# A change to a kernel

A Trainium2 kernel in raw Bass. Each change is traced through the code before it is run; then its result is given, and at the end why.

## The inputs

From the reference program:

~~~python
D_MODEL = 1024
BATCH = 1
SEQ = 1024
DEPTH = 1
GRID_W = 64
NORM_EPS = 1e-6
NEG_INF = -1e30
HY_D = D_MODEL // 4
HY_EMB = 33
HY_BANDS = (HY_EMB - 1) // 2
HY_FFN = 64
HY_MIN_DECAY = math.log(1e-2) / 1.5
HY_MAX_DECAY = math.log(1e-2) / 0.3
RW_N = 64
RW_D = D_MODEL // 2
RW_H = RW_D // RW_N
RW_W_LORA = 64
RW_A_LORA = 64
RW_G_LORA = 128
RW_GN_EPS = 64e-5
NA_HD = 64
NA_D = D_MODEL // 4
NA_H = NA_D // NA_HD
NA_KR = 8
NA_KC = 16
MIX_D = HY_D + RW_D + NA_D
IN_SIZES = (3 * HY_D, 3 * RW_D, RW_G_LORA, 2 * RW_W_LORA, 2 * RW_A_LORA, 3 * NA_D)
IN_D = sum(IN_SIZES)
MOE_GROUPS = 4
MOE_PER_GROUP = 8
MOE_EXPERTS = MOE_GROUPS * MOE_PER_GROUP
MOE_TOPK = 2
MOE_FF = 512
MOE_BLOCK = 256
kernel_name = 'hybrid_hyena_rwkv7_natten_hmoe_encoder'
~~~

The reference program's inputs, by name, type and shape:

~~~text
x: float32 [1, 1024, 1024]
norm1_g: float32 [1, 1024]
w_in: float32 [1, 1024, 3456]
hy_conv_w: float32 [1, 3, 768]
hy_conv_b: float32 [1, 768]
hy_w1: float32 [1, 33, 64]
hy_b1: float32 [1, 64]
hy_w2: float32 [1, 64, 64]
hy_b2: float32 [1, 64]
hy_w3: float32 [1, 64, 64]
hy_b3: float32 [1, 64]
hy_wout: float32 [1, 64, 512]
hy_freq: float32 [1, 64]
hy_skip: float32 [1, 256]
rw_mu: float32 [1, 3, 2, 512]
rw_w0: float32 [1, 2, 512]
rw_w2: float32 [1, 2, 64, 512]
rw_a0: float32 [1, 2, 512]
rw_a2: float32 [1, 2, 64, 512]
rw_kk: float32 [1, 512]
rw_ka: float32 [1, 512]
rw_rk: float32 [1, 8, 64]
rw_g2: float32 [1, 128, 512]
rw_ln_w: float32 [1, 512]
rw_ln_b: float32 [1, 512]
na_rpb: float32 [1, 4, 15, 31]
w_out: float32 [1, 1024, 1024]
norm2_g: float32 [1, 1024]
moe_wg: float32 [1, 1024, 4]
moe_bg: float32 [1, 4]
moe_we: float32 [1, 1024, 32]
moe_be: float32 [1, 32]
moe_w1: float32 [1, 32, 1024, 512]
moe_w3: float32 [1, 32, 1024, 512]
moe_w2: float32 [1, 32, 512, 1024]
norm_f_g: float32 [1024]
~~~

## The kernel

This version passes the check below. Parts that the changes do not touch are left out, as marked.

~~~python
import itertools
import math
import numpy as np
import concourse.bass as bass
from concourse import mybir
from contextlib import ExitStack, contextmanager
class Memory:
    pass
F32 = mybir.dt.float32
F32R = mybir.dt.float32r
I32 = mybir.dt.int32
U32 = mybir.dt.uint32
# ... lines 13 to 16 left out
P = 128
D = 1024
L = 1024
KD = D // P
NT = L // P
HALF = 512
# ... lines 23 to 26 left out
T_G, T_W, T_A, T_Q, T_NK, T_NV = 18, 19, 20, 21, 23, 25
# ... lines 28 to 32 left out
def bcast(ap, n, at=1):
# ... lines 34 to 43 left out
PAIRS = RW_D // P
CH = 64
# ... lines 46 to 52 stand in the diff
ORDER = [T_W, T_A, T_G]
for _p in range(PAIRS):
# ... lines 55 to 57 left out
def front(nc, A, S, sem):
    ctx = ExitStack()
    with ctx:
        sb = lambda n, s, t=F32: ctx.enter_context(nc.sbuf_tensor(n, s, t))
        ps = lambda n, s: ctx.enter_context(nc.psum_tensor(n, s, F32))
        xt = [S.proj[:, t, :] for t in (T_R + 1, T_R + 2, T_K + 1, T_K + 2, T_V + 1, T_Q, T_Q + 1, T_NK)]
        junk, gb = S.proj[:, T_NK + 1, :], S.proj[:, T_NV, :]
# ... lines 65 to 81 left out
        late = S.late
# ... lines 83 to 111 left out
        ep2, en2, ea2, a2 = ([halves[:, 2 * n + j, :] for j in range(2)] for n in range(4))
# ... lines 113 to 125 left out
        a_out, b_out, r_out, k_out = (sem(f"r_{n}_out") for n in ("a", "b", "r", "k"))
        v_out = [sem(f"r_v_out{j}") for j in range(2)]
        unit_done, rest_done = sem("r_unit"), sem("r_rest")
        span = lambda u: (u // 2, u % 2 * HF)
        pcol = lambda pair, c: par[:, pair, c:c + 1]
        with nc.Block() as block:
            @block.sync
            def _(e):
                e.dma_start(S.ident[:, :], A["ident"]).then_inc(g_in, 16)
                e.dma_start(gb, A["norm1_g"].to_broadcast([P, D])).then_inc(g_in, 16)
# ... lines 136 to 147 left out
                def store(u, d, slot, of, out):
                    p, at = span(u)
                    e.dma_start(S.ops[p, d, at // P:at // P + 4, :, slot, :].rearrange("t p c -> p t c"),
                                of.rearrange("p (t c) -> p t c", c=P)).then_inc(out, 16)
# ... lines 152 to 158 left out
                def others(u):
# ... lines 160 to 162 left out
                    for d in range(2):
                        e.wait_ge(ra_done, 2 * u + d + 1)
                        if d == 0:
                            store(u, d, OP_A, ea2[d], a_out)
                        else:
                            p, at = span(u)
                            for c in range(2):
# ... lines 170 to 178 stand in the diff
                        load(t // 2 - 1)
                for to, of in ((pos, "hy_pos"), (w1, "hy_w1"), (w2, "hy_w2"), (w3, "hy_w3"), (fb, "hy_fb"), (wout, "hy_wout")):
                    e.dma_start(to, A[of]).then_inc(fil_in, 16)
# ... lines 182 to 189 left out
                for g in range(2 * CT):
                    if g % 2 == 0 and g // 2 + 3 < CT:
                        load(g // 2 + 3)
                    if g == G0 + 2:
                        e.wait_ge(combined, NT)
                        for n, of in enumerate((fsum, fdif)):
                            e.dma_start(S.filter[:, n, :, :], of).then_inc(f_stored, 16)
# ... lines 197 to 204 left out
                for n, of in enumerate((S.fsum, S.fdif)):
                    e.dma_start(of, S.filter[:, n, :, :]).then_inc(f_back, 16)
                e.wait_ge(f_back, 32)
                e.wait_ge(cu_in, 16)
                for out in v_out:
                    e.wait_ge(out, 16 * UNITS)
            @block.tensor
            def _(e):
# ... lines 213 to 254 left out
                def lora_in(u, s):
                    p, at = span(u)
# ... lines 257 to 266 left out
                def squares_and_gate(u):
                    p, at = span(u)
# ... lines 269 to 277 left out
                    e.matmul(gated[:, :], lw[:, 2, :], S.proj[:, T_G, at:at + HF], start=True, stop=True).then_inc(gate_full, 1)
# ... lines 279 to 289 left out
                def turn_signal(n):
                    c, h = n // 2, n % 2
                    if n == 0:
                        e.wait_ge(bon_free, UNITS)
                        e.wait_ge(gate_free, UNITS)
# ... lines 295 to 333 left out
            def _(e):
# ... lines 335 to 346 left out
                def high(i):
# ... lines 348 to 350 left out
                    e.activation(wh[i % 2][:, :, :], raw(i), ACT.Copy).then_inc(w_high, 1)
                def keep(i):
                    if i == LATE:
                        e.wait_ge(rest_done, UNITS)
                    if i == LATE + 1:
                        e.wait_ge(v_out[0], 16 * UNITS)
                        e.wait_ge(v_out[1], 16 * UNITS)
# ... lines 358 to 364 left out
                    else:
# ... lines 366 to 368 left out
                        e.activation(S.proj[:, t, 0:HALF], pp[i % 2][0][:, :], ACT.Copy).then_inc(kept_a, 1)
                def middle(u):
                    p, at = span(u)
# ... lines 372 to 378 left out
                    e.activation(rr, S.proj[:, T_R + p, at:at + HF], ACT.Identity, scale=pcol(p, C_MID)).then_inc(mid_r, 1)
                    if u >= 1:
                        e.wait_ge(kk_free, u)
                    e.activation(kk, S.proj[:, T_K + p, at:at + HF], ACT.Identity, scale=pcol(p, C_MID + 1)).then_inc(mid_k, 1)
# ... lines 383 to 385 left out
                    e.activation(vv[u % 2], S.proj[:, T_V + p, at:at + HF], ACT.Identity, scale=pcol(p, C_MID + 2)).then_inc(mid_v, 1)
                def sigmoids(u, s):
                    p, at = span(u)
                    for d in range(2):
                        e.wait_ge(z_full, 4 * u + 2 * s + d + 1)
                        if s == 1 and u >= 1:
                            e.wait_ge(b_out, 32 * u)
                        e.activation((sg2, a2)[s][d], zw[d][:, :], ACT.Sigmoid, bias=pcol(p, (W0, A0)[s] + d)).then_inc(sig, 1)
                def key_squares(u):
                    p, at = span(u)
# ... lines 396 to 399 left out
                def key_scales(u):
                    p, at = span(u)
                    e.drain()
                    for d in range(2):
                        e.activation(kd2[d], a2[d], ACT.Identity, scale=pcol(p, C_KA), bias=pcol(p, C_KA1)).then_inc(kaff, 1)
                def exponentials(u):
                    c = DECAY_C
                    if u >= 1:
                        for out in (r_out, k_out):
                            e.wait_ge(out, 32 * u)
                        e.wait_ge(a_out, 48 * u)
                    e.wait_ge(x_done, 2 * u + 1)
                    e.activation(ep2[0], x2[0], ACT.Exp, scale=-c)
                    e.activation(en2[0], x2[0], ACT.Exp, scale=c)
# ... lines 414 to 421 left out
                def gate_copy(u):
                    e.wait_ge(gate_full, u + 1)
                    e.drain()
                    e.activation(x2[1], gated[:, :], ACT.Copy).then_inc(gate_done, 1)
                def gate_out(u):
                    p, at = span(u)
                    if u + 1 < UNITS:
                        e.wait_ge(shifted, 3 * u + 4)
                    e.activation(S.proj[:, T_R + p, at:at + HF], gated[:, :], ACT.Copy, scale=pcol(p, C_LNW)).then_inc(gate_free, 1)
                def scaled_signal(n):
# ... lines 432 to 434 left out
                    if n in (2, 3):
                        e.wait_ge(z_ready, 1)
                    if n == 4:
                        e.wait_ge(r_out, 32 * UNITS)
                        e.wait_ge(k_out, 32 * UNITS)
                    e.activation(conv_to(n), S.proj[:, T_HY + c, :], ACT.Identity, bias=vec[:, c, 3:4],
                                 scale=vec[:, c, 1:2]).then_inc(scaled, 1)
                for t in range(NT):
                    square_x(t)
# ... lines 444 to 502 left out
            def _(e):
# ... lines 504 to 523 left out
                def keep(i):
                    t = ORDER[i]
                    if i == LATE + 1:
                        e.wait_ge(v_out[0], 16 * UNITS)
                        e.wait_ge(v_out[1], 16 * UNITS)
# ... lines 529 to 577 left out
                def shifts(u):
                    p, at = span(u)
# ... lines 580 to 591 left out
                def outputs(u):
                    p, at = span(u)
                    out = S.proj[:, T_K + p, at:at + HF]
                    e.wait_ge(bon_full, u + 1)
                    e.tensor_tensor(out, bonus[:, :], vv[u % 2], ALU.mult).then_inc(bon_free, 1)
                    e.drain()
                    e.wait_ge(gate_done, u + 1)
                    e.scalar_tensor_tensor(out=out, in0=out, scalar=pcol(p, C_LNB), in1=x2[1], op0=ALU.add, op1=ALU.mult
                                           ).then_inc(rest_done, 1)
                def decays(u):
                    p, at = span(u)
# ... lines 603 to 620 left out
                def keys(u):
                    p, at = span(u)
# ... lines 623 to 638 left out
                def products(u):
                    p, at = span(u)
# ... lines 641 to 716 left out
ROWS = L // HD
# ... lines 718 to 721 left out
def mixers(nc, A, S, sem):
    ctx = ExitStack()
    with ctx:
        sb = lambda n, s, t=F32: ctx.enter_context(nc.sbuf_tensor(n, s, t))
# ... lines 726 to 771 left out
        with nc.Block() as block:
# ... lines 773 to 834 left out
            def _(e):
# ... lines 836 to 897 left out
                for r in range(ROWS):
# ... lines 899 to 914 left out
                    for p in range(NPAIR):
                        e.wait_ge(o_kept[p], r + 1)
                        e.transpose(f_ps[p], od[p][:, :], S.ident[:, :]).then_inc(f_full[p], 1)
# ... lines 918 to 921 left out
            def _(e):
# ... lines 923 to 980 left out
                def outputs(r):
                    e.drain()
                    for p in range(NPAIR):
                        e.wait_ge(o_full[p], r + 1)
                        e.tensor_scalar(od[p][0:HD, 0:HD], o_ps[p][0:HD, 0:HD], inv[0:HD, p:p + 1], None, ALU.mult)
                        e.tensor_scalar(od[p][HD:P, HD:P], o_ps[p][HD:P, HD:P], inv[HD:P, p:p + 1], None, ALU.mult
                                        ).then_inc(o_kept[p], 1)
# ... lines 988 to 1016 left out
            def _(e):
                def odd_sums(done, before):
                    for i in range(FH):
                        if before < 8 * i + 4 <= done:
# ... lines 1021 to 1023 left out
                            e.activation(odd[:, 0, :, :], pk[1], ACT.Copy).then_inc(k_odd, 1)
                        if before < 8 * i + 8 <= done:
                            e.wait_ge(z_full, i + 1)
                            e.activation(odd[:, 1, :, :], pzf[1], ACT.Copy).then_inc(z_odd, 1)
# ... lines 1028 to 1032 left out
                for r in range(ROWS):
# ... lines 1034 to 1037 left out
                    for p in range(NPAIR):
                        e.wait_ge(p_turned[p], r + 1)
                        e.activation(pt[p][:, :, :], t_ps[p][:, :, :], ACT.Copy).then_inc(p_kept[p], 1)
                    odd_sums(done_by(r - 1), done_by(r - 2))
LEVELS = 6
BACK = ([(co, i) for co in range(2) for i in range(FH - 1)] + [(co, FH - 1) for co in range(2)]
        + [(co, i) for co in range(2, 2 * HY_C) for i in range(FH)])
# ... lines 1045 to 1052 stand in the diff
def norm_unit(y, d, u):
    g, k = divmod(u, NT // 2)
# ... lines 1055 to 1097 left out
def load_operands(e, S, n):
    p, i = n // NT * GP, n % NT
    for g in range(GP):
        for d in range(2):
            t = i if d == 0 else NT - 1 - i
            e.dma_start(operands(S)[:, g, d, :, :], S.ops[p + g, d, t, :, :, :]).then_inc(S.op_in[g], 16)
def rwkv_scan(nc, A, S, sem):
    ctx = ExitStack()
    with ctx:
        sb = lambda n, s, t=F32: ctx.enter_context(nc.sbuf_tensor(n, s, t))
        ps = lambda n, s: ctx.enter_context(nc.psum_tensor(n, s, F32))
        room = lambda t, n: S.proj[:, t:t + n, :].rearrange("p t c -> p (t c)")
        n_rec = GP * 2 * 2 * SLOTS * CH
# ... lines 1111 to 1118 stand in the diff
        carry = sb("s_carry", [P, PAIRS, 2, NCH])
        al = sb("s_al", [P, LEVELS - 1, 2 * HU, CH])
# ... lines 1121 to 1127 stand in the diff
        stat = sb("s_stat", [P, 2, 2, 8])
        lv = [ps(f"s_lv{k}", [P, 2, HALF]) for k in range(GP)]
# ... lines 1130 to 1136 left out
        pub = [t.rearrange("p (u c) -> p u c", u=HU) for t in w[0:2]]
        mqb = [t.rearrange("p (e c) -> p e c", e=GP * 2) for t in w[0:2]]
        gb = [t.rearrange("p (d k c) -> p d k c", d=2, k=2) for t in w[0:2]]
        trb = [t.rearrange("p (s c) -> p s c", s=4) for t in w[2:4]]
        akvb = wb[0][:, :, 0:HU * CH].rearrange("p d (u c) -> p d u c", u=HU)
        yb = [t[:, 0:GP * 2 * CH].rearrange("p (g d c) -> p g d c", g=GP, d=2) for t in w[2:4]]
        nb = [t[:, GP * 2 * CH:HALF].rearrange("p (g d c) -> p g d c", g=GP, d=2) for t in w[2:4]]
        hs = [slice(0, CH), slice(CH, P)]
        slot = lambda g, h, d, s: rec[g][:, h, d, s * CH:(s + 1) * CH]
        units = [(h, d) for h in range(2) for d in range(2)]
        quarters = ((0, 0), (1, 1), (0, 1), (1, 0))
# ... lines 1148 to 1150 left out
        h1_ready, al_ready, t1_kept = sem("s_h1_ready"), sem("s_al_ready"), sem("s_t1_kept")
        x_full, x_kept, th_full, th_kept = sem("s_x_full"), sem("s_x_kept"), sem("s_th_full"), sem("s_th_kept")
# ... lines 1153 to 1160 stand in the diff
        unit_rows = lambda u: (4 + u if u < 4 else NT + u) + 1
# ... lines 1162 to 1166 left out
        with nc.Block() as block:
            @block.sync
            def _(e):
                e.wait_ge(op_free, 1)
                load_operands(e, S, 1)
                for n in range(STEPS):
                    e.wait_ge(g_kept, n * 2 + 2)
                    e.wait_ge(tm_kept, n * 4 + 4)
# ... lines 1175 to 1181 stand in the diff
                clear_past(e, S)
                for k in range(KD):
                    if k % 4 == 0:
                        e.wait_ge(summed_c, STEPS - 1 + k // 4)
                    e.dma_start(S.proj[:, WO_T + k, :], A["w_out"][:, k, :]).then_inc(S.wo_in[k // 2], 16)
            @block.tensor
            def _(e):
                mm = e.matmul
                def passes(n):
                    if not isinstance(n, int):
                        e.sem_inc(passed, 1)
                def inverse_applied(m):
                    e.wait_ge(hf_kept, m * 2 + 2)
                    e.wait_ge(akv_kept, m + 1)
                    passes(m)
                    for g in range(GP):
# ... lines 1198 to 1213 stand in the diff
                    passes(m)
# ... lines 1215 to 1250 stand in the diff
                            k = c if d == 0 else 1 - c
                            for h in hs:
                                i = mm(nb[k][h, g, d, :], mq[h, k, 2 * g + d, 0:CH], (st, mid)[c][h, g, d, :],
                                       start=False, stop=True, skip_group_check=True)
                    i.then_inc(c_full, 1)
                def outputs_by_state(m):
                    e.wait_ge(c_kept, m * 2 + 3)
                    passes(m)
                    for g in range(GP):
                        for d in range(2):
                            for h, c in quarters:
                                s0 = (st, mid)[c if d == 0 else 1 - c]
                                i = mm(yb[h][hs[c], g, d, :], mq[hs[h], c, 2 * g + d, CH:2 * CH], s0[hs[h], g, d, :],
                                       start=False, stop=True, skip_group_check=True)
# ... lines 1265 to 1289 stand in the diff
                        e.wait_ge(tm_kept, f * 4 + 2)
                    elif back is not None:
# ... lines 1292 to 1309 stand in the diff
                def level_one(n, back):
                    e.wait_ge(t1_kept, n + 1)
                    e.wait_ge(al_ready, n * LEVELS + 2)
                    passes(n)
# ... lines 1314 to 1321 left out
                def level_one_applied(n):
                    for g in range(GP):
# ... lines 1324 to 1327 left out
                        i.then_inc(t_done, 1)
                    for g in range(GP):
                        e.wait_ge(t_done, n * 2 + (g + 1))
                        passes(n)
                        for q, p, c in cells("qpc"):
                            i = mm(us[g][hs[p], c, q, :], xx[hs[c], g, p, q, :], h1[hs[c], g * HU + 2 * q + p, :], start=True, stop=True)
                        i.then_inc(th_full, 1)
# ... lines 1335 to 1341 stand in the diff
                        for q, p, c in cells("qpc" if l % 2 == 0 else "pqc"):
                            r, o = half_and_other(l, q, p)
                            b, k = half_and_other(max(l - 1, 2), q, p)
                            i = mm(xs[g][hs[r], c, o, :], al[hs[c], l - 1, g * HU + 2 * q + p, :], th[hs[c], g, b, 0, k, :],
# ... lines 1346 to 1363 left out
                def step(n, back, front):
                    def inside(l):
                        if l == 1:
# ... lines 1367 to 1374 stand in the diff
                            if front is not None:
                                products(front, 0, back)
                        if l == 4 and front is not None:
                            products(front, 1, back)
# ... lines 1379 to 1401 left out
                def first(f):
                    products(f, 0, None)
                    products(f, 1, None)
                    turn(f, 0, None)
# ... lines 1406 to 1414 stand in the diff
                    outputs_by_state(m)
# ... lines 1416 to 1420 left out
                step(STEPS - 1, STEPS - 2, None)
# ... lines 1422 to 1427 stand in the diff
                        i = e.tensor_tensor(mq[:, c, :, :], mqb[c][:, :, :],
                                            ir[m % 2][:, c, :, :, :].rearrange("p e q c -> p e (q c)"), ALU.add)
                    i.then_inc(mq_kept, 1)
                def states(m, c):
                    e.wait_ge(c_full, m * 2 + (c + 1))
                    if c == 1:
                        e.wait_ge(st_kept, m + 1)
                    p, i = m // NT * GP, m % NT
                    for d in range(2):
                        k = c if d == 0 else 1 - c
                        s = e.tensor_tensor((mid, following)[c][:, :, d, :], nb[k][:, :, d, :],
                                            carry[:, p:p + GP, d, 2 * i + c].unsqueeze(2).to_broadcast([P, GP, CH]),
                                            ALU.mult)
                    s.then_inc(c_kept, 1)
# ... lines 1442 to 1456 stand in the diff
                    e.transpose(t1[:, :, :].rearrange("p u c -> p (u c)"), h1[:, :, :].rearrange("p u c -> p (u c)")
                                ).then_inc(t1_kept, 1)
                def step(n, back, front):
                    for l in range(1, LEVELS):
                        for g in range(GP):
# ... lines 1462 to 1467 stand in the diff
                            maps(back)
# ... lines 1469 to 1486 left out
                def first(f):
                    products(f, 0)
                    products(f, 1)
                    turned_kept(f, 0)
                    turned_kept(f, 1)
                    blocks(f)
# ... lines 1493 to 1498 stand in the diff
                    unit_variance(e, y, stat, NORM_UNITS - 2, (u_squared, NORM_UNITS - 1), u_eps)
# ... lines 1500 to 1507 left out
                e.sem_inc(c_kept, 1)
                e.sem_inc(st_kept, 1)
                e.wait_ge(eyes_ready, 1)
                steps(first, step, last)
# ... lines 1512 to 1520 stand in the diff
                    yt = y.rearrange("p d (a i) c -> p a i d c", i=NT)
                    for h in range(2):
                        o = e.activation(yt[:, p * GP:(p + 1) * GP, TILE_ORDER.index(i), :, hs[h]], yb[h][:, :, :, :], ACT.Copy)
                    o.then_inc(y_kept, 1)
                    e.wait_ge(c_kept, m * 2 + 3)
# ... lines 1526 to 1532 stand in the diff
                    e.activation(ir[j][:, :, :, 1, :].rearrange("p c e t -> p e c t"),
                                 op[:, :, :, OP_R, :].rearrange("p g d (c t) -> p (g d) c t", c=2), ACT.Copy
                                 ).then_inc(op_free, 1)
                def a_k_v(f):
                    e.wait_ge(akv_full, f + 1)
                    for g in range(GP):
                        i = e.activation(rec[g][:, :, :, 0:CH].rearrange("p h d c -> p d h c"), akvb[:, :, 2 * g:2 * g + 2, :], ACT.Copy)
                    i.then_inc(akv_kept, 1)
# ... lines 1541 to 1544 left out
                def step(n, back, front):
                    if back is not None:
                        inverse_applied(back)
                    for l in range(1, LEVELS):
# ... lines 1549 to 1552 left out
                        if l < LEVELS - 1:
                            for g in range(GP):
                                e.wait_ge(th_full, n * 10 + (2 * (l - 1) + g + 1))
                                e.activation(th[:, g, :, :, :, :].rearrange("p b k q c -> p b (k q c)"), both[g], ACT.Copy
                                             ).then_inc(th_kept, 1)
                        if l == 4 and front is not None:
# ... lines 1559 to 1572 stand in the diff
                    outputs(m)
                    unit_root(e, stat, NORM_UNITS - 2, (u_eps, NORM_UNITS - 1), u_root)
# ... lines 1575 to 1581 left out
                e.activation(eyes[:, :, :], bcast(eye[:, :], HU), ACT.Copy).then_inc(eyes_ready, 1)
                steps(first, step, last)
            @block.gpsimd
            def _(e):
# ... lines 1586 to 1592 stand in the diff
                            e.wait_ge(th_full, before * 10 + 2)
                        e.tensor_tensor(hh, ab, bcast(level[:, 0, :], HU), ALU.mult)
                        e.drain()
# ... lines 1596 to 1602 stand in the diff
                        e.tensor_tensor(al[:, l - 1, :, :], ab, bcast(level[:, l, :], 2 * HU), ALU.mult).then_inc(al_ready, 1)
                def unit(u):
# ... lines 1605 to 1618 left out
FF = 512
# ... lines 1620 to 1623 left out
def output_and_router(nc, A, S, sem, w_in):
    ctx = ExitStack()
    with ctx:
        sb = lambda n, s, t=F32: ctx.enter_context(nc.sbuf_tensor(n, s, t))
# ... lines 1628 to 1631 left out
        gb = sb("o_g", [P, D])
# ... lines 1633 to 1638 left out
        at = lambda n, s, t: nc.alloc_sbuf_tensor_at(n, s, F32R, offset=S.proj_at + t * L * 4)
# ... lines 1640 to 1669 left out
        room, xg = expert_room(S), expert_rows_room(S)
        with nc.Block() as block:
            @block.sync
            def _(e):
                e.dma_start(wr[:, :, :], A["w_router"]).then_inc(par_in, 16)
                e.dma_start(br[:, :], A["b_router"].to_broadcast([P, NL])).then_inc(par_in, 16)
                e.dma_start(gb[:, :], A["norm2_g"].to_broadcast([P, D])).then_inc(par_in, 16)
# ... lines 1677 to 1708 left out
            def _(e):
# ... lines 1710 to 1774 left out
                e.matmul(ptot, tri[:, 1, :], sofar[:, NT, :], start=False, stop=True, skip_group_check=True).then_inc(ids_full, 1)
# ... lines 1776 to 1936 left out
def load_matrix(e, A, room, n, j, which, done):
    of = A[("moe_w1", "moe_w3", "moe_w2")[n]]
    e.dma_start(room[n][j], of[ds(which, 1), :, :, :].rearrange("o p k c -> (o p) k c")).then_inc(done, 16)
def experts(nc, A, S, sem, w_in):
    ctx = ExitStack()
    with ctx:
        sb = lambda n, s, t=F32: ctx.enter_context(nc.sbuf_tensor(n, s, t))
# ... lines 1944 to 1946 left out
        act, at = S.proj[:, 26, 0:FF], S.proj[:, 26, FF:2 * FF].rearrange("p (k c) -> p k c", c=P)
# ... lines 1948 to 1955 left out
        py = [ps(f"e_py{j}", [P, HALF]) for j in range(2)]
# ... lines 1957 to 1961 left out
        stepped, passed = sem("e_stepped"), sem("e_passed")
        NP = EXPERTS // 2
        Q, ROWS = EXPERTS, 2 * NT
# ... lines 1965 to 1968 left out
        base, slot, beyond_at, is_over = (sb(f"q_{n}", [P, ROWS]) for n in ("base", "slot", "beyond", "is_over"))
# ... lines 1970 to 2317 left out
def combine(nc, A, S, sem, out):
    ctx = ExitStack()
    with ctx:
        sb = lambda n, s, t=F32: ctx.enter_context(nc.sbuf_tensor(n, s, t))
        ps = lambda n, s: ctx.enter_context(nc.psum_tensor(n, s, F32))
        gb = S.proj[:, 8, :]
# ... lines 2324 to 2334 left out
        with nc.Block() as block:
# ... lines 2336 to 2361 left out
            def _(e):
# ... lines 2363 to 2370 left out
                for t in range(NT):
# ... lines 2372 to 2378 left out
                    whole = acc[t // 2][:, :, :].rearrange("p h c -> p (h c)") if on_pe(t) else S.x2[:, t, :]
# ... lines 2380 to 2382 left out
            def _(e):
# ... lines 2384 to 2387 left out
                for t in range(NT):
                    if on_pe(t):
                        e.wait_ge(acc_full, t // 2 + 1)
                        whole = acc[t // 2][:, :, :].rearrange("p h c -> p (h c)")
                    else:
                        e.wait_ge(summed, t // 2 + 1)
                        whole = S.x2[:, t, :]
# ... lines 2395 to 2401 left out
    def sem(name, kept=False):
        s = (whole if kept else ctx).enter_context(nc.semaphore(name))
        if not kept:
            used.append(s)
        return s
    yield sem
    S.cleared.close()
    S.cleared, S.past = ctx, used
# ... lines 2410 to 2415 left out
        sb = lambda n, s, t=F32: ctx.enter_context(nc.sbuf_tensor(n, s, t))
        S = Memory()
        S.cleared, S.past = ExitStack(), []
        S.proj = sb("proj", [P, CT, L])
        S.proj_at = nc.sbuf_base - CT * L * 4
        S.ident, S.ones = sb("ident", [P, P]), sb("ones", [P, 1])
        S.rpar = sb("rpar", [P, PAIRS, N_PAR])
        S.carry = sb("carry", [P, PAIRS, 2, NCH])
        S.norm = sb("hy_norm", [P, HY_C])
        S.x2 = S.proj[:, 0:NT, :]
        dram = lambda n, s, t=F32: nc.dram_tensor(n, s, t, kind="Internal").ap()
        S.ops = dram("scan_operands", (PAIRS, 2, NT, P, N_OP, P))
        S.filter = dram("hyena_filter", (P, 2, NT, HY_D))
        S.h2d = dram("h2_rows", (L, D))
        S.ys = dram("expert_rows", (BLOCKS, BLK, D))
        views = lambda t: S.proj[:, t:t + 2, :].rearrange("p t (n c) -> p (t n) c", c=HY_D)
        S.ztok, S.fsum, S.fdif = (views(T_HY + 2 * j) for j in range(3))
        S.cu0 = S.proj[:, T_V + 2:T_V + 4, :].rearrange("p t c -> p (t c)").rearrange(
            "p (o s n f) -> p o s n f", o=2, s=2, n=HT)
        held = ExitStack()
        S.late = held.enter_context(nc.sbuf_tensor("late", [P, 4, L], F32, side="right"))
        with semaphores(nc, ctx, S) as sem:
            front(nc, A, S, sem)
        S.mix = sb("mix", [P, KD, L])
        S.mask = S.proj[:, T_HY, 0:2 * P].rearrange("p (k c) -> p k c", k=2)
        S.level = S.proj[:, T_HY, 2 * P:2 * P + LEVELS * CH].rearrange("p (l c) -> p l c", l=LEVELS)
# ... lines 2442 to 2445 left out
        S.logits, S.gate = sb("logits", [P, NT, NL]), sb("gate", [P, NT, 2])
        S.place = sb("place", [P, NT, 2], U32)
        S.ids = sb("ids", [P, BLOCKS + 1], U32)
        S.picked = sb("picked", [P, NT, 2, EXPERTS])
        S.rank = sb("rank", [P, NT, 2])
        S.total = sb("total", [P, EXPERTS])
        S.gmax, S.top = sb("gmax", [P, NT]), sb("top", [P, 2, NT])
        S.token, S.iota = sb("token", [P, NT]), sb("iota", [P, P])
        S.idx = [sb(f"idx{j}", [P, 1], U32) for j in range(2)]
        S.over = sb("over", [P, OVER + 1], I32)
# ... lines 2456 to 2466 left out
def hyena_consts(I):
    L=1024; D=256
# ... lines 2469 to 2506 left out
def rw_consts(I):
    o={}
    L=1024
# ... lines 2510 to 2542 left out
    I = {name: np.asarray(a) for name, a in inputs.items()}
# ... lines 2544 to 2555 left out
~~~

## The check

Each version is built for the chip and then run in the instruction-level simulator with its race detector on. The run must end, and the outputs must be finite and agree with the reference within bounds. A version can fail by a data race, a semaphore race, a deadlock, NaN or inf, wrong values, a read of memory that it has not written, or a refusal by the build. The simulator fills memory that was never written with NaN and refuses most reads of bytes that still belong to an earlier tile.

## Change 1, to the kernel above

~~~diff
--- before.py
+++ after.py
@@ -46,7 +46,7 @@
 NCH = L // CH
 DECAY_C = float(np.exp(-0.5))
 MU_R, MU_K, MU_V, W0, A0, C_KK, C_KA, C_RK, C_LNW, C_LNB, C_MID, C_KA1, N_PAR = 0, 2, 4, 6, 8, 10, 11, 12, 13, 14, 15, 18, 19
-OP_R, OP_A, OP_K, OP_V, OP_B, N_OP = 0, 1, 2, 3, 4, 5
+OP_R, OP_A, OP_V, OP_KB, N_OP = 0, 1, 2, 3, 5
 HF = HALF
 UNITS = 2 * PAIRS
 G0 = 13
@@ -170,9 +170,13 @@
                                 e.dma_start(S.ops[p, d, at // P:at // P + 4, :, OP_A, (1 - c) * CH:(2 - c) * CH].rearrange("t p c -> p t c"),
                                             ea2[d].rearrange("p (t k c) -> p t k c", k=2, c=CH)[:, :, c, :]).then_inc(a_out, 16)
                         e.wait_ge(b_done, 2 * u + d + 1)
-                        store(u, d, OP_B, a2[d], b_out)
+                        p, at = span(u)
+                        kb = S.ops[p, d, at // P:at // P + 4, :, OP_KB:OP_KB + 2, :].rearrange("t p s c -> p t (s c)")
+                        e.dma_start(kb[:, :, CH:3 * CH], a2[d].rearrange("p (t c) -> p t c", c=P)).then_inc(b_out, 16)
                         e.wait_ge(k_done, 2 * u + d + 1)
-                        store(u, d, OP_K, en2[d], k_out)
+                        for c in range(2):
+                            e.dma_start(kb[:, :, 3 * c * CH:(3 * c + 1) * CH],
+                                        en2[d].rearrange("p (t k c) -> p t k c", k=2, c=CH)[:, :, c, :]).then_inc(k_out, 16)
                 for t in range(NT):
                     e.dma_start(xt[t], A["x"][t * P:(t + 1) * P, :]).then_inc(x_in[t], 16)
                     if t in (2, 4):
@@ -1045,8 +1049,9 @@
 TILES = PAIRS * NT
 GP = 2
 STEPS = TILES // GP
-SLOTS = 9
-S_AKV, S_A, S_K, S_V, S_B, S_BR, S_BA, S_KR, S_KA = range(SLOTS)
+SLOTS = 8
+S_V, S_A, S_S0, S_S1, S_Y0, S_BA, S_Y1, S_KA = range(SLOTS)
+S_AKV, S_VU, S_S, S_Y, REC_SLOTS = 0, (8, 9), (S_S0, S_S1), (S_Y0, S_Y1), 10
 HU = 4
 TILE_ORDER = [3, 4, 2, 5, 1, 6, 0, 7]
 NORM_UNITS = 8
@@ -1111,8 +1116,9 @@
         op, op_in = operands(S), S.op_in
         fresh = [room(T_G, 9)[:, j * n_rec:(j + 1) * n_rec].rearrange("p (g h d c) -> p g h d c", g=GP, h=2, d=2)
                  for j in range(2)]
-        spare = room(1, 5)[:, GP * 2 * N_OP * P:GP * 2 * N_OP * P + n_rec // GP]
-        rec = [r.rearrange("p (h d c) -> p h d c", h=2, d=2) for r in (spare, sb("s_rec", [P, n_rec // GP])[:, :])]
+        half_rec = 2 * 2 * REC_SLOTS * CH
+        spare = room(1, 5)[:, GP * 2 * N_OP * P:GP * 2 * N_OP * P + half_rec]
+        rec = [r.rearrange("p (h d c) -> p h d c", h=2, d=2) for r in (spare, sb("s_rec", [P, half_rec])[:, :])]
         y = room(T_K, 8).rearrange("p (d n c) -> p d n c", d=2, n=TILES)
         mask, level = S.mask, S.level
         eye, eyes = sb("s_eye", [P, CH]), sb("s_eyes", [P, HU, CH])
@@ -1121,7 +1127,7 @@
         h1, t1 = sb("s_h1", [P, 2 * HU, CH]), sb("s_t1", [P, 2 * HU, CH])
         th, xx = sb("s_th", [P, GP, 2, 2, 2, CH]), sb("s_xx", [P, GP, 2, 2, CH])
         hf = sb("s_hf", [P, GP, HU, CH])
-        pu = sb("s_pu", [P, 2, HU, 2 * CH])
+        pw = sb("s_pw", [P, 2, HU, CH])
         ir = [sb(f"s_ir{j}", [P, 2, GP * 2, 2, CH]) for j in range(2)]
         mq = sb("s_mq", [P, 2, GP * 2, 2 * CH])
         st, mid, following = (sb(f"s_{n}", [P, GP, 2, CH]) for n in ("st", "mid", "following"))
@@ -1153,8 +1159,8 @@
         hf_kept, akv_full, akv_kept = sem("s_hf_kept"), sem("s_akv_full"), sem("s_akv_kept")
         pu_full, pu_kept, mq_full, mq_kept = sem("s_pu_full"), sem("s_pu_kept"), sem("s_mq_full"), sem("s_mq_kept")
         c_full, c_kept, y_full, y_kept = sem("s_c_full"), sem("s_c_kept"), sem("s_y_full"), sem("s_y_kept")
-        by_u, summed_c, t_done = sem("s_by_u"), sem("s_summed_c"), sem("s_t_done")
-        rec_in, st_kept, passed = [sem(f"s_rec_in{g}") for g in range(GP)], sem("s_st_kept"), sem("s_passed")
+        summed_c, t_done = sem("s_summed_c"), sem("s_t_done")
+        rec_in, st_kept, passed = sem("s_rec_in"), sem("s_st_kept"), sem("s_passed")
         u_summed, u_centred, u_squared, u_eps, u_root, u_normed = (
             sem(f"s_u_{n}") for n in ("summed", "centred", "squared", "eps", "root", "normed"))
         unit_of = lambda n: n - 6 if 6 <= n < 10 else n - 10 if 14 <= n < STEPS else None
@@ -1175,7 +1181,10 @@
                     if n:
                         e.wait_ge(summed_c, n)
                     for g in range(GP):
-                        e.dma_start(rec[g][:, :, :, CH:SLOTS * CH], fresh[n % 2][:, g, :, :, CH:SLOTS * CH]).then_inc(rec_in[g], 16)
+                        e.dma_start(rec[g][:, :, :, CH:SLOTS * CH], fresh[n % 2][:, g, :, :, CH:SLOTS * CH]).then_inc(rec_in, 16)
+                        for c in range(2):
+                            e.dma_start(rec[g][hs[c], :, :, S_VU[c] * CH:(S_VU[c] + 1) * CH],
+                                        fresh[n % 2][hs[c], g, :, :, S_V * CH:(S_V + 1) * CH]).then_inc(rec_in, 16)
                     if n + 2 < STEPS:
                         e.wait_ge(op_free, n + 2)
                         load_operands(e, S, n + 2)
@@ -1198,16 +1207,16 @@
                         for u, (h, d) in enumerate(units):
                             for c in range(2):
                                 r = hs[c ^ d]
-                                i = mm(pub[d][hs[c], 2 * g + h, :], hf[r, g, u, :], rec[g][r, h, d, 0:2 * CH], start=True, stop=True)
+                                i = mm(pub[d][hs[1 - c], 2 * g + h, :], hf[r, g, u, :], rec[g][r, h, d, 0:2 * CH], start=True, stop=True)
                             if g == GP - 1 and h == 1:
                                 i.then_inc(pu_full, 1)
-                def outputs_by_v(m):
+                def outputs(m):
                     e.wait_ge(tm_kept, STEPS * 4 if isinstance(m, int) and m == STEPS - 1 else m * 4 + 8)
                     passes(m)
                     for g in range(GP):
                         for h, d in units:
-                            for c in hs:
-                                mm(yb[h][c, g, d, :], slot(g, h, d, S_KR)[c, :], slot(g, h, d, S_V)[c, :],
+                            for c in range(2):
+                                mm(yb[h][hs[c], g, d, :], slot(g, h, d, S_Y[c]), slot(g, h, d, S_VU[c]),
                                    start=(g == 0 and d == 0), stop=False, skip_group_check=True)
                 def chunk_maps(m):
                     e.wait_ge(pu_kept, m * 2 + 2)
@@ -1215,36 +1224,23 @@
                     for g in range(GP):
                         for d in range(2):
                             for c, h in quarters:
-                                i = mm(mqb[c][hs[h], 2 * g + d, :], pu[hs[c], d, 2 * g + h, CH:2 * CH],
-                                       rec[g][hs[c], h, d, S_B * CH:(S_BR + 1) * CH], start=True, stop=True)
+                                b_br = rec[g][hs[1 - c], h, d, :].rearrange("p (s c) -> p s c", c=CH)[:, S_S[c]:S_Y[c] + 1:S_Y[c] - S_S[c], :]
+                                i = mm(mqb[c][hs[h], 2 * g + d, :], pw[hs[1 - c], d, 2 * g + h, :], b_br, start=True, stop=True)
                     i.then_inc(mq_full, 1)
                 def chunk_sums(m):
-                    e.wait_ge(by_u, m + 1)
-                    passes(m)
                     for g in range(GP):
                         for d in range(2):
                             for c, h in quarters:
-                                r = hs[c]
-                                mm(nb[c][hs[h], g, d, :], slot(g, h, d, S_B)[r, :], pu[r, d, 2 * g + h, 0:CH],
-                                   start=False, stop=False, skip_group_check=True)
-                            for c, h in quarters:
-                                r = hs[c]
-                                i = mm(nb[c][hs[h], g, d, :], slot(g, h, d, S_K)[r, :], slot(g, h, d, S_V)[r, :],
+                                i = mm(nb[c][hs[h], g, d, :], slot(g, h, d, S_S[c]), slot(g, h, d, S_VU[c]),
                                        start=False, stop=False, skip_group_check=True)
                     i.then_inc(summed_c, 1)
-                def outputs_by_u(m):
-                    for g in range(GP):
-                        for h, d in units:
-                            for c in hs:
-                                i = mm(yb[h][c, g, d, :], slot(g, h, d, S_BR)[c, :], pu[c, d, 2 * g + h, 0:CH],
-                                       start=False, stop=False, skip_group_check=True)
-                    i.then_inc(by_u, 1)
                 def states(m, c):
                     if c == 0:
                         e.wait_ge(mq_kept, m + 1)
                         e.wait_ge(summed_c, m + 1)
                         e.wait_ge(st_kept, m + 1)
-                    e.wait_ge(c_kept, m * 2 + (c + 1))
+                    else:
+                        e.wait_ge(c_kept, m * 2 + 2)
                     passes(m)
                     for g in range(GP):
                         for d in range(2):
@@ -1265,25 +1261,33 @@
                     i.then_inc(y_full, 1)
                 def products(f, g, back):
                     e.wait_ge(op_in[g], f * 32 + 32)
-                    if g == 0:
-                        if back is not None:
-                            e.wait_ge(mq_kept, back + 1)
-                    else:
+                    if g == 1:
                         e.wait_ge(g_kept, f * 2 + 1)
                     passes(f)
-                    for k, s in ((0, OP_B), (1, OP_K)):
+                    for d in range(2):
+                        a = [c ^ d for c in range(2)]
+                        ra = op[:, g, d, OP_R:OP_A + 1, :].rearrange("p s (c t) -> p (s c) t", c=2)
+                        r_of, a_of = (0, 1), (2 + d, 3 - d)
+                        whole = [ra[:, r_of[c]:a_of[c] + 1:a_of[c] - r_of[c], :] for c in range(2)]
+                        room = [gb[h][:, d, :, :].rearrange("p k (s c) -> p (k s) c", c=CH) for h in range(2)]
                         for h, c in quarters:
-                            mm(gb[h][hs[c], 0, k, :], op[hs[h], g, 0, s, hs[c]],
-                               op[hs[h], g, 0, OP_R:OP_A + 1, hs[c]], start=True, stop=True)
-                    ra = op[:, g, 1, OP_R:OP_A + 1, :].rearrange("p s (c t) -> p (s c) t", c=2)
-                    for h, c in quarters:
-                        mm(gb[h][hs[c], 1, 1, :], op[hs[h], g, 1, OP_K, hs[c]],
-                           ra[hs[h], 0:4:3, :] if c == 0 else ra[hs[h], 1:3, :], start=True, stop=True)
-                    for h, c in quarters:
-                        mm(gb[h][hs[c], 1, 0, 0:CH], op[hs[h], g, 1, OP_B, hs[c]], ra[hs[h], c, :], start=True, stop=True)
-                    for h, c in quarters:
-                        i = mm(gb[h][hs[1 - c], 1, 0, CH:2 * CH], op[hs[h], g, 1, OP_B, hs[c]], ra[hs[h], 3 - c, :],
-                               start=True, stop=True)
+                            k, b = op[hs[h], g, d, OP_KB + c, hs[c]], op[hs[h], g, d, OP_KB + c, hs[1 - c]]
+                            if c == 1:
+                                mm(room[h][hs[c], 2:4, :], k, whole[c][hs[h]], start=True, stop=True)
+                            elif d == 1:
+                                mm(room[h][hs[1 - c], 0:2, :], b, whole[c][hs[h]], start=True, stop=True)
+                        for h, c in quarters:
+                            k, b = op[hs[h], g, d, OP_KB + c, hs[c]], op[hs[h], g, d, OP_KB + c, hs[1 - c]]
+                            if c == 0:
+                                mm(room[h][hs[c], 0, :], k, ra[hs[h], r_of[c], :], start=True, stop=True)
+                            if c == 1 or d == 0:
+                                mm(room[h][hs[1 - c], 2 * c, :], b, ra[hs[h], r_of[c], :], start=True, stop=True)
+                        for h, c in quarters:
+                            k, b = op[hs[h], g, d, OP_KB + c, hs[c]], op[hs[h], g, d, OP_KB + c, hs[1 - c]]
+                            if c == 0:
+                                i = mm(room[h][hs[c], 3, :], k, ra[hs[h], a_of[c], :], start=True, stop=True)
+                            if c == 1 or d == 0:
+                                i = mm(room[h][hs[a[c]], 1, :], b, ra[hs[h], a_of[c], :], start=True, stop=True)
                     i.then_inc(g_full, 1)
                 def turn(f, g, back):
                     if g == 1:
@@ -1292,18 +1296,18 @@
                         e.wait_ge(y_kept, back + 1)
                     passes(f)
                     for d in range(2):
-                        for s in range(OP_A, N_OP):
-                            i = e.transpose(trb[d][:, s - OP_A, :], op[:, g, d, s, :], S.ident[:, :])
+                        for to, of in ((S_V, OP_V), (S_A, OP_A), (S_S0, OP_KB), (S_S1, OP_KB + 1)):
+                            i = e.transpose(trb[d][:, to, :], op[:, g, d, of, :], S.ident[:, :])
                     i.then_inc(turned, 1)
                 def a_k_v(f):
                     e.wait_ge(g_kept, STEPS * 2 if isinstance(f, int) and f == STEPS - 1 else f * 2 + 4)
+                    e.wait_ge(rec_in, f * 96 + 96)
+                    passes(f)
                     for g in range(GP):
-                        e.wait_ge(rec_in[g], f * 16 + 16)
-                        passes(f)
                         for h, d in units:
                             for c in range(2):
                                 i = mm(akvb[hs[c ^ d], d, 2 * g + h, :], slot(g, h, d, S_KA)[hs[c], :],
-                                       slot(g, h, d, S_V)[hs[c], :], start=True, stop=True)
+                                       slot(g, h, d, S_VU[c])[hs[c], :], start=True, stop=True)
                     i.then_inc(akv_full, 1)
                 cells = lambda order: [tuple(dict(zip(order, bits))[k] for k in "qpc")
                                        for bits in itertools.product(range(2), repeat=3)]
@@ -1335,7 +1339,8 @@
                 def half_and_other(l, q, p):
                     return (p, q) if l % 2 == 0 else (q, p)
                 def level(n, l):
-                    e.wait_ge(al_ready, n * LEVELS + (l + 1))
+                    if l == 2:
+                        e.wait_ge(al_ready, n * LEVELS + LEVELS)
                     for g in range(GP):
                         e.wait_ge(th_kept, n * 8 + (2 * (l - 2) + g + 1))
                         passes(n)
@@ -1367,8 +1372,7 @@
                             if back is not None:
                                 inverse_applied(back)
                         if l == 2 and back is not None:
-                            outputs_by_v(back)
-                            outputs_by_u(back)
+                            outputs(back)
                         if l == 3:
                             if back is not None:
                                 states(back, 1)
@@ -1406,9 +1410,8 @@
                     turn(f, 1, None)
                 def last(m):
                     inverse_applied(m)
-                    outputs_by_v(m)
                     chunk_maps(m)
-                    outputs_by_u(m)
+                    outputs(m)
                     chunk_sums(m)
                     states(m, 0)
                     states(m, 1)
@@ -1422,6 +1425,13 @@
                 last(STEPS - 1)
             @block.vector
             def _(e):
+                def inverse_applied(m):
+                    e.wait_ge(pu_full, m * 2 + 2)
+                    for g in range(GP):
+                        for c in range(2):
+                            e.tensor_copy(rec[g][hs[1 - c], :, 1, S_VU[c] * CH:(S_VU[c] + 1) * CH],
+                                          pub[1][hs[1 - c], 2 * g:2 * g + 2, 0:CH])
+                    e.tensor_copy(pw[:, 1, :, :], pub[1][:, :, CH:2 * CH]).then_inc(pu_kept, 1)
                 def maps(m):
                     e.wait_ge(mq_full, m + 1)
                     for c in range(2):
@@ -1442,15 +1452,14 @@
                 def products(f, g):
                     e.wait_ge(g_full, f * 2 + (g + 1))
                     if f > 1:
-                        e.wait_ge(rec_in[0], f * 16 - 16)
-                        e.wait_ge(rec_in[1], f * 16 - 16)
+                        e.wait_ge(rec_in, f * 96 - 96)
                     for h in range(2):
-                        i = e.tensor_tensor(fresh[f % 2][:, g, h, :, S_BR * CH:SLOTS * CH].rearrange("p d (k c) -> p d k c", k=2),
+                        i = e.tensor_tensor(fresh[f % 2][:, g, h, :, S_Y0 * CH:SLOTS * CH].rearrange("p d (k c) -> p d k c", k=2),
                                             gb[h][:, :, :, :], bcast(mask[:, :, :], 2, 2), ALU.mult)
                     i.then_inc(g_kept, 1)
                 def turned_kept(f, g):
                     e.wait_ge(turned, f * 2 + (g + 1))
-                    e.tensor_copy(fresh[f % 2][:, g, :, 1, S_A * CH:S_BR * CH].rearrange("p h (s c) -> p h s c", c=CH),
+                    e.tensor_copy(fresh[f % 2][:, g, :, 1, S_V * CH:S_Y0 * CH].rearrange("p h (s c) -> p h s c", c=CH),
                                   trb[1].rearrange("p s (h c) -> p h s c", h=2)).then_inc(tm_kept, 1)
                 def blocks(f):
                     e.wait_ge(h1_ready, f * 2 + 2)
@@ -1462,6 +1471,8 @@
                             e.wait_ge(x_full, n * 10 + (2 * (l - 1) + g + 1))
                             e.tensor_tensor(xx[:, g, :, :, :].rearrange("p b q c -> p b (q c)"), lv[g][:, :, 0:2 * CH],
                                             eyes[:, :, :].rearrange("p (b q) c -> p b (q c)", b=2), ALU.add).then_inc(x_kept, 1)
+                        if l == 1 and back is not None:
+                            inverse_applied(back)
                         if l == 1 and unit_of(n) is not None:
                             unit_mean(e, y, stat, unit_of(n), (u_summed, unit_of(n) + 1))
                         if l == 2 and back is not None:
@@ -1493,6 +1504,7 @@
                 def last(m):
                     unit_mean(e, y, stat, NORM_UNITS - 2, (u_summed, NORM_UNITS - 1))
                     unit_centre(e, y, stat, NORM_UNITS - 2, u_centred)
+                    inverse_applied(m)
                     maps(m)
                     states(m, 0)
                     states(m, 1)
@@ -1512,9 +1524,12 @@
             @block.scalar
             def _(e):
                 def inverse_applied(m):
-                    for d in range(2):
-                        e.wait_ge(pu_full, m * 2 + (d + 1))
-                        e.activation(pu[:, d, :, :], pub[d][:, :, :], ACT.Copy).then_inc(pu_kept, 1)
+                    e.wait_ge(pu_full, m * 2 + 1)
+                    for g in range(GP):
+                        for c in range(2):
+                            e.activation(rec[g][hs[1 - c], :, 0, S_VU[c] * CH:(S_VU[c] + 1) * CH],
+                                         pub[0][hs[1 - c], 2 * g:2 * g + 2, 0:CH], ACT.Copy)
+                    e.activation(pw[:, 0, :, :], pub[0][:, :, CH:2 * CH], ACT.Copy).then_inc(pu_kept, 1)
                 def outputs(m):
                     p, i = m // NT, m % NT
                     e.wait_ge(y_full, m + 1)
@@ -1526,7 +1541,7 @@
                     e.activation(st[:, :, :, :], following[:, :, :, :], ACT.Copy).then_inc(st_kept, 1)
                 def turned_kept(f, g):
                     e.wait_ge(turned, f * 2 + (g + 1))
-                    e.activation(fresh[f % 2][:, g, :, 0, S_A * CH:S_BR * CH].rearrange("p h (s c) -> p h s c", c=CH),
+                    e.activation(fresh[f % 2][:, g, :, 0, S_V * CH:S_Y0 * CH].rearrange("p h (s c) -> p h s c", c=CH),
                                  trb[0].rearrange("p s (h c) -> p h s c", h=2), ACT.Copy).then_inc(tm_kept, 1)
                 def receptances(f):
                     j = f % 2
@@ -1559,14 +1574,14 @@
                             turned_kept(front, 0)
                     if unit_of(n) is not None:
                         unit_root(e, stat, unit_of(n), (u_eps, unit_of(n) + 1), u_root)
-                    if front is not None:
-                        turned_kept(front, 1)
-                        receptances(front)
-                    a_k_v(n)
                     for g in range(GP):
                         e.wait_ge(th_full, n * 10 + (8 + g + 1))
                         e.activation(hf[:, g, :, :].rearrange("p (b q) c -> p b q c", b=2), ts[g][:, :, :, :], ACT.Copy
                                      ).then_inc(hf_kept, 1)
+                    a_k_v(n)
+                    if front is not None:
+                        turned_kept(front, 1)
+                        receptances(front)
                 def last(m):
                     inverse_applied(m)
                     unit_square(e, y, NORM_UNITS - 2, (u_centred, NORM_UNITS - 1), u_squared)
@@ -1586,7 +1601,7 @@
                 e.wait_ge(eye_ready, 1)
                 def levels(f, before):
                     for g in range(GP):
-                        ab = fresh[f % 2][:, g, :, :, S_BA * CH:S_KR * CH].rearrange("p h d c -> p (h d) c")
+                        ab = fresh[f % 2][:, g, :, :, S_BA * CH:(S_BA + 1) * CH].rearrange("p h d c -> p (h d) c")
                         hh = h1[:, g * HU:(g + 1) * HU, :]
                         e.wait_ge(g_kept, f * 2 + (g + 1))
                         if before is not None and g == 0:
@@ -1596,7 +1611,7 @@
                         e.tensor_tensor(hh, hh, bcast(eye[:, :], HU), ALU.add).then_inc(h1_ready, 1)
                         e.tensor_tensor(al[:, 0, g * HU:(g + 1) * HU, :], ab, bcast(level[:, 1, :], HU), ALU.mult
                                         ).then_inc(al_ready, 1)
-                    ab = fresh[f % 2][:, :, :, :, S_BA * CH:S_KR * CH].rearrange("p g h d c -> p (g h d) c")
+                    ab = fresh[f % 2][:, :, :, :, S_BA * CH:(S_BA + 1) * CH].rearrange("p g h d c -> p (g h d) c")
                     for l in range(2, LEVELS):
                         if before is not None:
                             e.wait_ge(x_full, before * 10 + 2 * l)
~~~

### Trace

1. Hunks in order.
- Constants: OP_K and OP_B go; OP_V=2, OP_KB=3 (two slots, 3 and 4), N_OP stays 5.
- `others(u)` in `front`: b is stored to the middle 2*CH of the KB pair, k to its outer quarters by two DMAs per d, all on `k_out`.
- Slots: SLOTS 9 to 8, REC_SLOTS 10, new names S_S, S_Y, S_VU.
- `rec`, `spare`: 10 slots for each h and d.
- `pu` (doubled width) becomes `pw`.
- Semaphores: `by_u` goes, `rec_in` becomes one.
- Sync in the scan: six DMAs per step on `rec_in`.
- Tensor: `inverse_applied`, `outputs`, `chunk_maps`, `chunk_sums`, `states`, `products`, `turn`, `a_k_v`, `level`, and call orders.
- Vector: new `inverse_applied`, `rec_in` counts, slot ranges. Scalar: `inverse_applied`, slot ranges, `hf` moved before `a_k_v`. GpSimd: one-slot slices of S_BA.

2. Does the DRAM layout match its readers? `kb` flattens slots 3 and 4 into 256 columns. `kb[:, :, CH:3 * CH]` takes b: columns 64..127 hold b of chunk 0, 128..191 b of chunk 1. `3 * c * CH` gives 0..63 for k chunk 0 and 192..255 for k chunk 1. So slot 3 is [k0|b0] and slot 4 is [b1|k1]. The readers use `OP_KB + c, hs[c]` for k and `hs[1 - c]` for b: c=0 reads k0 and b0, c=1 reads k1 and b1. The layout agrees.

3. Semaphore counts in `front`. For each unit u and each d, the old code made one k store: 16 per d, 32 per unit. The new lines are:
`for c in range(2): e.dma_start(kb[:, :, 3 * c * CH:...], en2[d]...).then_inc(k_out, 16)`
That is 2 per d, 4 per unit, 64 per unit. b remains one DMA per d, 32 per unit, and `e.wait_ge(b_out, 32 * u)` still agrees. The a stores are 16 for d=0 and 2*16 for d=1, 48 per unit, and `e.wait_ge(a_out, 48 * u)` agrees.

4. Who waits on `k_out`? Printed and unchanged on the scalar engine:
`for out in (r_out, k_out): e.wait_ge(out, 32 * u)`
in `exponentials(u)`, guarded by `u >= 1`. Trip u=1: unit 0 contributes 64, the wait asks 32. Trip u=2: 128 are due, 64 asked. Trip u=7 (UNITS = 2 * 4 = 8): 448 due, 224 asked. In `scaled_signal`, n=4: 512 due, `32 * UNITS` = 256 asked. The wait no longer means that every store of the previous unit has finished.

5. Is the wait at u=1 ambiguous? Unit 0 issues (d=0,c=0), (d=0,c=1), (d=1,c=0), (d=1,c=1) from the sync queue. Between the d=0 and d=1 pairs sync only waits on `ra_done`, `b_done` and `k_done`; no printed line makes it wait for `k_out`. All four can be in flight. The Trainium skill's DMA page says completion is not FIFO per issuing engine, and that a semaphore shared by two DMAs in flight can reach a count through the later one's partial increments. So, leaving earlier waits aside, 32 can be met by d=0's pair, by one store of each d, or by fractions of all four. Different increments can meet this wait, if no earlier wait already covers them.

6. What does it guard? Next comes `e.activation(en2[0], x2[0], ACT.Exp, scale=c)`, which overwrites the source of the d=0 stores, and `en2` holds two such halves. With k_out at 32 from a mixed set of completions, a k DMA may still be reading en2[0]. Can another wait order it? `a_out >= 48 * u` counts stores issued earlier, from `ea2`. `r_out` counts stores of r. `x_done` comes from the vector engine; part of `decays` is left out, so whether it waits on a store cannot be read. Completion of other DMAs proves nothing about these k DMAs. Lines 414 to 421 are also left out, but the first en2 write, printed, stands before them. Nothing printed closes this.

7. Does the build refuse anything before that? `spare`: 2*2*5*128 = 2560 columns, plus `half_rec` = 2*2*10*64 = 2560, makes 5120, exactly `room(1, 5)` = 5*1024. `fresh`: n_rec = 2*2*2*8*64 = 4096, twice is 8192, within 9216. `s_rec` grows from 2304 to 2560 floats (+1 KiB), `s_pw` shrinks from 1024 to 512 (-2 KiB). Space falls.

8. New operands. `b_br` for c=0 slices 2:5:2, slots 2 and 4; for c=1 it slices 3:7:3, slots 3 and 6: two blocks of 64, 128 moving columns. `pw[hs[1 - c], ...]` and `b_br` share partitions. In `products`, `whole` for d=0 takes `ra` rows 0:3:2 and 1:4:2; for d=1, rows 0:4:3 and 1:3:1. All are two blocks inside four. The vector engine's copies read PSUM `pub[1]` and write SBUF, which is allowed. No refusal follows.

9. Scan counts, briefly. `rec_in` takes per g one whole copy and two V copies: 3*16*2 = 96 per step. `a_k_v` waits `f * 96 + 96`, and vector `products` waits `f * 96 - 96`, which for f=2 is step 0's full 96. These agree, because the next step's copies wait for `summed_c`. `pu_kept` gets one increment from scalar and one from vector, and `chunk_maps` waits `m * 2 + 2`: full sum. S_VU slots 8 and 9: the c half `hs[c]` comes by DMA, the half `hs[1 - c]` from `pub`, so `outputs`, contracting 128 rows, has both halves written. The later stages show no earlier failure.

10. Weighing. `front` runs before the scan, so its fault comes first. The stale `32 * u` against 64 per unit is present from u=1 on every schedule. It is met first at the wait, where four unordered DMA increments can each help reach 32; the en2 overwrite is the data race behind it, met later. The forecast is failure by a semaphore race at `k_out`, with a report as a data race on `en2` the nearest alternative.

Verdict before the run: it fails with a semaphore race (chance of passing: 5 in 100).

### Result

The version failed with a data race.

~~~text
RaceCondition: Single-core race (core 0)
WRITE(late) without proper synchronization with prior op READ(late) that updates r_k_out to 48, but this WRITE only waited on r_k_out >= 32. The prior op is SDMA packets on HWDGE queue of SP (qSPDynamicHW) engines 0,1,2,3,4,5,6,7,8,9,10,11,12,13,14,15 (#47 on engine 0).
Prior Instruction I-119 :  SP DMACopy wait:S[r_k_done]>=2 out=[dt.float32@scan_operands_set+655744:[[640, 128], [81920, 4], [1, 64]]] in=[dt.float32@late_set+1536:[[4096, 128], [128, 4], [1, 64]]] queue=qSPDynamicHW mode=Copy oob_is_err=True cce_op=AluOpType.bypass single_packet=False ant_dge_precooked=True  update:S[r_k_out]+=16
Current Instruction I-2272 : ACT Activation out=[dt.float32@late_set+1536:[[4096, 128], [1, 512]]] in=[dt.float32@proj_set+22016:[[27648, 128], [1, 512]], 0, 0.6065306597126334, 0] func=ActivationFunctionType.Exp 
~~~

## Trying a fix

Step 4 found it: `k_out` gains 64 per unit, and `32 * u` is stale. I-119 is unit 0's third k store (count 48), still reading `en2[1]` (late+1536) when I-2272 overwrites it after waiting 32. Both printed waits need 64 per unit.

~~~diff
--- before.py
+++ after.py
@@ -410,6 +410,6 @@
                     c = DECAY_C
                     if u >= 1:
-                        for out in (r_out, k_out):
-                            e.wait_ge(out, 32 * u)
+                        e.wait_ge(r_out, 32 * u)
+                        e.wait_ge(k_out, 64 * u)
                         e.wait_ge(a_out, 48 * u)
                     e.wait_ge(x_done, 2 * u + 1)
@@ -441,5 +441,5 @@
                     if n == 4:
                         e.wait_ge(r_out, 32 * UNITS)
-                        e.wait_ge(k_out, 32 * UNITS)
+                        e.wait_ge(k_out, 64 * UNITS)
                     e.activation(conv_to(n), S.proj[:, T_HY + c, :], ACT.Identity, bias=vec[:, c, 3:4],
                                  scale=vec[:, c, 1:2]).then_inc(scaled, 1)
~~~

At u=1 the wait asks for 64, which only all four k stores of unit 0 can supply, because unit 1's k stores follow this wait through its exponentials. The end wait asks 512, exactly the total, so neither wait can starve. Both keep their places and no memory changes. The remaining risk is a left-out wait on `k_out`, or a fault in the reworked scan that the first message hid; its printed counts agree. Chance of passing: 86 in 100.

The patched version passed the check.

The run confirms that 64 per unit orders the stores before the overwrite; the patched version was not run on a chip. The patch cures the fault and keeps the split stores. That unit 1's k stores "follow this wait through its exponentials" is likely, but rests partly on left-out lines. The last wait, 512, was not tested alone.

## Why change 1 failed

The deciding rule is in the message: a store that brings the count to 48 is not covered by a wait for 32. A wait on a DMA's own semaphore protects its source only when its count takes in that DMA's full increment. In the passing kernel each d made one k store, so 32 was a unit's full total and covered both halves of `en2`.

A chip could be harmed too: by the Trainium skill's page on DMA only the full increments mean that the transfer is done, so `en2[1]` could change while still being read.

The trace in hindsight. Steps 3 and 4 have the right cause and count (64 due, 32 asked). Steps 6 and 10 go wrong, and step 5 in part. Step 10 took step 5's "Different increments can meet this wait" to be what the check reports, without asking which store lies beyond the awaited count. Step 10's "four unordered DMA increments" leaves out the earlier waits that step 5 set aside. On a chip, step 5's "by one store of each d" cannot occur: the four stores have one shape, which the message shows on engines 0 to 15, and by the Trainium skill's DMA page an increment lands on each engine only after those of the stores issued before it. There, only across engines are they unordered. Step 6 then followed `e.activation(en2[0], x2[0], ACT.Exp, scale=c)`. The d=0 stores are issued first and bring the count to 16 and 32, which the message's accounting treats as covered; the store it names reads the other half.

Step 6 also errs in saying that `a_out >= 48 * u` counts stores issued earlier and that other DMAs prove nothing. Unit 0's d=1 a stores are issued after its d=0 k stores, and by the Trainium skill's DMA page an increment lands only after every earlier write of its SDMA engine. Where both run on all 16 engines, that wait covers the reads of `en2[0]`; it does not cover the d=1 k stores, which are issued after the a stores.

So the buffer overwrite is the fault, not one behind a semaphore race as step 10 ranked it. The stale final wait, also counted in step 4, is mended in the patched version. The numbers of steps 7 to 9 hold on recount.

To carry over. When one DMA is split into several on the same semaphore, recount every wait on it, the final one included. A wait below the total issued can leave the stores' source buffers open to overwriting, so list which stores lie beyond the awaited count and look for another wait that orders them before their buffers are written again.
